# A change to a kernel

A Trainium2 kernel in Tile. Each change is traced through the code before it is run; then its result is given, and at the end why.

## The inputs

From the reference program:

~~~python
D_MODEL = 1024
BATCH = 1
SEQ = 256
DEPTH = 4
N_MIXERS = 3
EPS = 1e-6
D_FF = 2816
CONV_WIDTH = 3
MLA_HEADS = 16
Q_LORA = 256
KV_LORA = 128
QK_NOPE = 64
QK_ROPE = 32
QK_HEAD = QK_NOPE + QK_ROPE
V_HEAD = 64
ROPE_THETA = 10000.0
Q_BLOCK = 128
SG_WIDTH = D_MODEL
SG_GROUPS = 8
SG_CHUNK = 128
N_A = (DEPTH + 2) // 3
N_B = (DEPTH + 1) // 3
N_C = DEPTH // 3
kernel_name = "hybrid_interleaved_macaron_trunk"
_drawn_inputs = setup_inputs
def setup_inputs(seed: int = 0) -> dict:
    key = jax.random.key(seed)
    ks = jax.random.split(key, 24)
    def nrm(k, shape, fan_in):
        return jax.random.normal(k, shape, jnp.float32) * fan_in ** -0.5
    def gain(k, shape):
        return 1.0 + 0.05 * jax.random.normal(k, shape, jnp.float32)
    x = jax.random.normal(ks[0], (BATCH, SEQ, D_MODEL), jnp.float32)
    start = jax.random.randint(ks[1], (BATCH,), 0, 4096, dtype=jnp.int32)
    positions = (start[:, None] + jnp.arange(SEQ, dtype=jnp.int32)[None, :]).astype(jnp.int32)
    return {
        "x": x,
        "positions": positions,
        "norm_g": gain(ks[2], (DEPTH, 3, D_MODEL)),
        "ffn_gate": nrm(ks[3], (DEPTH, 2, D_MODEL, D_FF), D_MODEL),
        "ffn_up": nrm(ks[4], (DEPTH, 2, D_MODEL, D_FF), D_MODEL),
        "ffn_down": nrm(ks[5], (DEPTH, 2, D_FF, D_MODEL), D_FF),
        "conv_w_in": nrm(ks[6], (N_A, D_MODEL, 3 * D_MODEL), D_MODEL),
        "conv_k": nrm(ks[7], (N_A, CONV_WIDTH, D_MODEL), CONV_WIDTH),
        "conv_w_out": nrm(ks[8], (N_A, D_MODEL, D_MODEL), D_MODEL),
        "mla_w_a": nrm(ks[9], (N_B, D_MODEL, Q_LORA + KV_LORA + QK_ROPE), D_MODEL),
        "mla_q_norm": gain(ks[10], (N_B, Q_LORA)),
        "mla_w_uq": nrm(ks[11], (N_B, Q_LORA, MLA_HEADS * QK_HEAD), Q_LORA),
        "mla_kv_norm": gain(ks[12], (N_B, KV_LORA)),
        "mla_w_ukv": nrm(ks[13], (N_B, KV_LORA, MLA_HEADS * (QK_NOPE + V_HEAD)), KV_LORA),
        "mla_q_gain": gain(ks[14], (N_B, QK_HEAD)),
        "mla_k_gain": gain(ks[15], (N_B, QK_HEAD)),
        "mla_w_o": nrm(ks[16], (N_B, MLA_HEADS * V_HEAD, D_MODEL), MLA_HEADS * V_HEAD),
        "sg_w_in": nrm(ks[17], (N_C, D_MODEL, 2 * SG_WIDTH), D_MODEL),
        "sg_v_norm": gain(ks[18], (N_C, SG_WIDTH)),
        "sg_w_s": nrm(ks[19], (N_C, SG_GROUPS, SG_CHUNK, SG_CHUNK), SG_CHUNK),
        "sg_b": 1.0 + 0.1 * jax.random.normal(ks[20], (N_C, SG_GROUPS, SG_CHUNK), jnp.float32),
        "sg_w_out": nrm(ks[21], (N_C, SG_WIDTH, D_MODEL), SG_WIDTH),
    }
def setup_inputs(seed=0):
    import zlib
    import numpy as np
    out = dict(_drawn_inputs(seed))
    spreads = {}
    factors = {'mla_q_norm': 6.496,
     'mla_kv_norm': 4.813,
     'mla_q_gain': 6.925,
     'mla_k_gain': 6.985,
     'sg_v_norm': 12.716,
     'sg_b': 4.614}
    for name, (base, spread) in spreads.items():
        noise = np.random.default_rng([zlib.crc32(name.encode()), seed]).standard_normal(out[name].shape)
        drawn = base * np.exp(spread * noise) if base else spread * noise
        out[name] = __import__('jax').numpy.asarray(drawn.astype(out[name].dtype))
    for name, factor in factors.items():
        out[name] = (out[name] * factor).astype(out[name].dtype)
    return out
~~~

## The kernel

This version passes the check below. Parts that the changes do not touch are left out, as marked.

~~~python
import math
from collections import deque
from contextlib import ExitStack
from fractions import Fraction
import numpy as np
import concourse.bass as bass
import concourse.tile as tile
from concourse import bass_utils, mybir
from concourse._compat import with_exitstack
from concourse.masks import make_identity
F32 = mybir.dt.float32
F32R = mybir.dt.float32r
BF16 = mybir.dt.bfloat16
I32 = mybir.dt.int32
AF = mybir.ActivationFunctionType
ALU = mybir.AluOpType
AX = mybir.AxisListType
PSUM = bass.MemoryType.PSUM
DRAM = bass.MemoryType.DRAM
ET = mybir.EngineType
P = 128
D = 1024
SEQ = 256
NT = SEQ // P
NK = D // P
DFF = 2816
EPS = 1e-6
DEPTH = 4
HEADS = 16
QL, KVL = 256, 128
NOPE, ROPE, VH = 64, 32, 64
QH = NOPE + ROPE
GROUPS = 8
MASKED = -(2.0 ** 100)
UNIT = 1024
N_UNITS = 9
N_RAW = 6
N_SLOTS = 29
N_BIG = 4
N_DRAM = 5
AHEAD = 4
CHAIN_AHEAD = 3
LAG = 4
CLOSE_AT, CLOSE_LAG = 10, 1
H_READ, H_TAKE, SEVENS_READ = 7, 2, 5
SEVENS, RATE, SETUP_RATE = (3, 4), 1.5, 0.8
SEVENS_TAIL = 10
DOWN_TAIL, OUT_TAIL = 12, 4
X_TURN, X_WRITE, X_READ, X_TAKE = 2, 1, 3, 12
IDLE_FIRST, IDLE_DMA, IDLE_PE, IDLE_MLA = 1, 2, 2, 4
K_POOL, K_SUM, K_SCALE, K_TURN, Q_ROPE, Q_TURN, Q_SUM, Q_WAIT = 2, 2, 3, 2, 1, 3, 3, 3
Q_POOL, R_POOL = 2, 0
S_TURN, PV, O_TURN, O_WAIT = (5, 4), 2, 2, (3, 3)
T0_PACE = 2
C_TURN, C_WAIT = 2, 0
U_WAIT = (4, 0)
WARM = (4, 6)
MANUAL = {ET.PE, ET.Activation, ET.DVE, ET.Pool, ET.SP}
FF_CHUNKS = [(c, min(512, DFF - c)) for c in range(0, DFF, 512)]
class Blank:
    def __getattr__(self, _):
        return self
    def __call__(self, *_, **__):
        return self
    def __getitem__(self, _):
        return self
class Weights:
    def __init__(self, nc, raw_pool, pool, matrices, order):
        self.nc, self.raw_pool, self.pool, self.matrices = nc, raw_pool, pool, matrices
        self.rehearsed = order is None
        self.order = order or []
        self.index = {key: n for n, key in enumerate(self.order)}
        self.made = []
        self.half_made = []
        self.loaded = []
        self.held = 0
        self.wanted = 0
    def load(self, upto):
        while len(self.loaded) < min(upto, len(self.order)):
            m, k, n, c0, width, _ = self.order[len(self.loaded)]
            view = self.matrices[m[0]][m[1:]].rearrange("(kt p) n -> p kt n", p=P)[:, k : k + n, c0 : c0 + width]
            raw = self.raw_pool.tile([P, n, width], F32, tag="raw", name=f"raw{len(self.loaded)}")
            self.nc.sync.dma_start(out=raw, in_=view)
            self.loaded.append(raw)
    def make(self):
        u = len(self.made)
        if u == len(self.order):
            return
        _, _, n, _, width, _ = self.order[u]
        self.load(u + 1)
        hi = self.pool.tile([P, n, width], F32R, tag="whi", name=f"whi{u}")
        lo = self.pool.tile([P, n, width], F32R, tag="wlo", name=f"wlo{u}")
        for part in self.parts(u, n):
            self.nc.scalar.activation(hi[:, part], self.loaded[u][:, part], AF.Copy)
        self.made.append((hi, lo, n))
        self.half_made.append((hi, lo, self.loaded[u], u + 1 + N_RAW, self.parts(u, n)))
    def parts(self, u, n):
        return [slice(k, k + 1) for k in range(n)] if u < 2 else [slice(0, n)]
    def complete(self):
        for hi, lo, src, upto, parts in self.half_made:
            for part in parts:
                self.nc.vector.tensor_tensor(out=lo[:, part], in0=src[:, part], in1=hi[:, part].bitcast(F32), op=ALU.subtract)
            self.wanted = max(self.wanted, upto)
        self.half_made.clear()
        self.hold(0)
    def hold(self, by):
        self.held += by
        if not self.held:
            self.load(self.wanted)
    def get(self, key, ahead):
        if self.rehearsed:
            if key not in self.index:
                self.index[key] = len(self.order)
                self.order.append(key)
            return Blank(), Blank(), key[2]
        u = self.index[key]
        for _ in range(2):
            if len(self.made) < min(len(self.order), u + ahead):
                self.make()
        return self.made[u]
@with_exitstack
def trunk(ctx: ExitStack, tc: tile.TileContext, x, positions, norm_g, ffn_gate, ffn_up, ffn_down,
          conv_w_in, conv_k, conv_w_out, mla_w_a, mla_q_norm, mla_w_uq, mla_kv_norm, mla_w_ukv,
          mla_q_gain, mla_k_gain, mla_w_o, sg_w_in, sg_v_norm, sg_w_s, sg_b, sg_w_out, out):
    const = ctx.enter_context(tc.tile_pool(name="const", bufs=1))
    raw_pool = ctx.enter_context(tc.tile_pool(name="raw", bufs=N_RAW))
    sevens_pool = ctx.enter_context(tc.tile_pool(name="sevens", bufs=1))
    w_pool = ctx.enter_context(tc.tile_pool(name="w", bufs=N_UNITS))
    slots = ctx.enter_context(tc.tile_pool(name="slots", bufs=N_SLOTS))
    bigs = ctx.enter_context(tc.tile_pool(name="bigs", bufs=N_BIG))
    small = ctx.enter_context(tc.tile_pool(name="small", bufs=8))
    dram = ctx.enter_context(tc.tile_pool(name="dram", bufs=N_DRAM, space=DRAM))
    banks = ctx.enter_context(tc.tile_pool(name="banks", bufs=8, space=PSUM))
    pools = const, raw_pool, sevens_pool, w_pool, slots, bigs, small, dram, banks
    ins = (x, positions, norm_g, ffn_gate, ffn_up, ffn_down, conv_w_in, conv_k, conv_w_out, mla_w_a, mla_q_norm, mla_w_uq,
           mla_kv_norm, mla_w_ukv, mla_q_gain, mla_k_gain, mla_w_o, sg_w_in, sg_v_norm, sg_w_s, sg_b, sg_w_out, out)
    order = program(Blank(), [Blank()] * len(pools), None, *ins)
    with tc.manual_schedule(engines=MANUAL):
        program(tc.nc, pools, order, *ins)
def program(nc, pools, order, x, positions, norm_g, ffn_gate, ffn_up, ffn_down,
            conv_w_in, conv_k, conv_w_out, mla_w_a, mla_q_norm, mla_w_uq, mla_kv_norm, mla_w_ukv,
            mla_q_gain, mla_k_gain, mla_w_o, sg_w_in, sg_v_norm, sg_w_s, sg_b, sg_w_out, out):
    const, raw_pool, sevens_pool, w_pool, slots, bigs, small, dram, banks = pools
    ids = [0]
    def name(tag):
        ids[0] += 1
        return f"{tag}_{ids[0]}"
    def slot(shape, dtype=F32):
        return slots.tile(shape, dtype, tag="s", name=name("s"))
    def big(shape):
        return bigs.tile(shape, F32, tag="big", name=name("big"))
    def acc():
        return banks.tile([P, 512], F32, tag="bank", name=name("acc"))
    def trp():
        return banks.tile([P, 4, P], F32, tag="bank", name=name("tr"))
    def tiny(n, tag, bufs=4):
        return small.tile([P, n], F32, tag=tag, name=name(tag), bufs=bufs)
    def fixed(shape, tag, dtype=F32):
        return const.tile(shape, dtype, tag=tag, name=tag)
    turn = [0]
    put_off = []
    def later(turns, fn):
        ids[0] += 1
        put_off.append((turn[0] + turns, ids[0], fn))
    def run_due():
        due = sorted(p for p in put_off if p[0] <= turn[0])
        for p in due:
            put_off.remove(p)
        for p in due:
            p[2]()
    matrices = {
        "gate": ffn_gate, "up": ffn_up, "down": ffn_down, "conv_in": conv_w_in, "conv_out": conv_w_out, "w_a": mla_w_a,
        "w_ukv": mla_w_ukv, "w_uq": mla_w_uq, "w_o": mla_w_o, "sg_in": sg_w_in, "sg_out": sg_w_out}
    W = Weights(nc, raw_pool, w_pool, matrices, order)
    in_chain = [False] * NT
# ... lines 176 to 180 left out
    def unit(t, m, k, n, c0, width):
        copy = 0
        if own[t]:
            own[t] -= 1
            copy = 1
        return W.get((m, k, n, c0, width, copy), AHEAD if not any(in_chain) else CHAIN_AHEAD)
    xs = [fixed([P, D], f"x{t}") for t in range(NT)]
    ident = fixed([P, P], "ident")
# ... lines 189 to 193 left out
    C_CONV, C_SGB, C_QN, C_KVN, C_QG, C_KG = 0, 48, 56, 58, 59, 60
    columns = [fixed([P, n], f"columns{i}") for i, n in enumerate(n_rows)]
    rows = [slot([P, P]) for _ in range(2)]
    def make_columns(n):
        tr = trp()
        nc.tensor.transpose(tr[:, 0, : n_rows[n]], rows[n][: n_rows[n]], ident[: n_rows[n], : n_rows[n]])
        nc.vector.tensor_copy(out=columns[n], in_=tr[:, 0, : n_rows[n]])
    def column(at, n=1):
        return columns[1][:, at : at + n]
    def start():
        nc.sync.dma_start(out=xs[0][:, : D // 2], in_=x[0, :P, : D // 2])
        nc.scalar.dma_start(out=rows[0][: n_rows[0]], in_=norm_g.rearrange("i j (k p) -> (i j k) p", p=P))
        nc.sync.dma_start(out=xs[0][:, D // 2 :], in_=x[0, :P, D // 2 :])
        W.load(2)
        for t in range(1, NT):
            nc.sync.dma_start(out=xs[t], in_=x[0, t * P : (t + 1) * P, :])
        if order is not None:
            make_identity(nc, ident)
        nc.gpsimd.memset(neg_half, -0.5)
        nc.gpsimd.memset(half, 0.5)
        nc.vector.tensor_copy(out=ident_r, in_=ident)
        warm = acc()
        scrap = tiny(1, "scrap", 1)
        def warm_up(n):
            for _ in range(n):
                nc.tensor.matmul(warm, lhsT=ident_r, rhs=ident_r.unsqueeze(1).broadcast_to([P, 4, P]), start=True, stop=True)
        warm_up(WARM[0])
        later(3, lambda: warm_up(WARM[1]))
        later(4, lambda: nc.vector.tensor_copy(out=scrap, in_=warm[:, :1]))
        make_columns(0)
        for n in range(2, 5):
            later(n, W.make)
        nc.gpsimd.memset(rows[1], 0.0)
        at = 0
        for src in (conv_k.rearrange("a w (k p) -> (a w k) p", p=P), sg_b[0], mla_q_norm.rearrange("o (k p) -> (o k) p", p=P),
                    mla_kv_norm, mla_q_gain, mla_k_gain):
            nc.gpsimd.dma_start(out=rows[1][at : at + src.shape[0], : src.shape[1]], in_=src)
            at += src.shape[0]
        later(40, lambda: make_columns(1))
        causal = slot([P, P])
        nc.gpsimd.memset(causal, 0.0)
        nc.gpsimd.affine_select(out=causal, in_=causal, compare_op=ALU.is_ge, fill=MASKED, base=0,
                                pattern=[[-1, P]], channel_multiplier=1)
        later(41, lambda: nc.vector.tensor_copy(out=causal_r, in_=causal))
    def split(src, shape):
        hi, lo = slot(shape, F32R), slot(shape, F32R)
        nc.scalar.activation(hi, src, AF.Copy)
        nc.vector.tensor_tensor(out=lo, in0=src, in1=hi.bitcast(F32), op=ALU.subtract)
        return hi, lo
    def transposed(parts):
        tr = trp()
        for n, part in enumerate(parts):
            nc.tensor.transpose(tr[: part.shape[-1], n, :], part, ident)
        return tr
    def lhs_of(src, n):
        tr = transposed([src[:, k * P : (k + 1) * P] for k in range(n)])
        return split(tr[:, :n, :], [P, n, P])
    class Turned:
        def __init__(self, z, n):
            self.n = n
            self.d = dram.tile([4, 32, 4, n, 32], F32, tag="turn", name=name("turn"))
            later(1, lambda: nc.sync.dma_start(out=self.d.rearrange("i a j k b -> (i a) j k b"), in_=z))
        def read(self):
            self.y = (big if self.n > 4 else slot)([P, 4, self.n, 32])
            for j in range(4):
                nc.sync.dma_start(out=self.y[32 * j : 32 * j + 32], in_=self.d[:, :, j].rearrange("i a k b -> a i k b"))
        def take(self, k):
            m = min(4, self.n - k)
            hi, lo = slot([P, m, P], F32R), slot([P, m, P], F32R)
            src = self.y[:, :, k : k + m].rearrange("p i k b -> p k i b")
            nc.scalar.activation(hi.rearrange("p k (i b) -> p k i b", b=32), src, AF.Copy)
            nc.vector.tensor_tensor(out=lo.rearrange("p k (i b) -> p k i b", b=32), in0=src,
                                    in1=hi.bitcast(F32).rearrange("p k (i b) -> p k i b", b=32), op=ALU.subtract)
            return hi, lo
    def products(banks, a, k, w, wk, cols, first, last):
        ah, al, wh, wl = a[0], a[1], w[0], w[1]
        for ps, c in zip(banks, cols):
            nc.tensor.matmul(ps, lhsT=ah[:, k, :], rhs=wh[:, wk, c], start=first, stop=False)
            nc.tensor.matmul(ps, lhsT=ah[:, k, :], rhs=wl[:, wk, c], start=False, stop=False)
        for ps, c in zip(banks, cols):
            nc.tensor.matmul(ps, lhsT=al[:, k, :], rhs=wh[:, wk, c], start=False, stop=last)
    def linear(t, a, m, c0, width, n_kt, ps=None, k0=0, k1=None):
        ps = ps or acc()
        k = k0
        while k < (k1 or n_kt):
            w = unit(t, m, k, UNIT // width, c0, width)
            for j in range(w[2]):
                products([ps[:, :width]], a[(k + j) // 4], (k + j) % 4, w, j, [slice(0, width)], k + j == 0, k + j == n_kt - 1)
            k += w[2]
            if k < n_kt:
                yield
        return ps
    def linear_group(t, a, parts, width, n_kt):
        ps = [acc() for _ in parts]
        for k0 in range(0, n_kt, n_kt // 2):
            for n, (m, c0, done) in enumerate(parts):
                yield from linear(t, a, m, c0, width, n_kt, ps[n], k0, k0 + n_kt // 2)
                if k0:
                    done(ps[n])
                    yield
    def rows_into_x(t, a, m, ks, tail, factor, then):
        ps = [acc(), acc()]
        cols = [slice(0, 512), slice(512, 1024)]
        for n, k in enumerate(ks[: len(ks) - tail]):
            products(ps, a(k), k % 4, unit(t, m, k, 1, 0, D), 0, cols, n == 0, False)
            yield
        for h in range(2):
            for n in range(len(ks) - tail, len(ks), 2):
                k = ks[n]
                w = unit(t, m, k, 2, 512 * h, 512)
                for j in range(2):
                    products([ps[h]], a(k + j), (k + j) % 4, w, j, [cols[0]], n + j == 0, n + j == len(ks) - 1)
                if n < len(ks) - 2:
                    yield
            residual(t, ps[h], h, factor)
            if then is not None:
                prepare_x(t, h, min(X_TAKE, tail) if tail > OUT_TAIL and not h else X_TAKE, *then)
            else:
                (nc.sync, nc.scalar)[h].dma_start(out=out[0, t * P : (t + 1) * P, 512 * h : 512 * h + 512], in_=x_half(t, h))
            if h == 0:
                yield
        in_chain[t] = True
    def power(src, bias, scale, width, tag):
        m = tiny(width, "ms")
        nc.gpsimd.tensor_scalar(m, src, scale, bias, op0=ALU.mult, op1=ALU.add)
        r = tiny(width, tag)
        nc.gpsimd.tensor_tensor(out=r, in0=m, in1=neg_half[:, :width], op=ALU.pow)
        return r
# ... lines 322 to 324 left out
    def square_sum(src):
        ss = tiny(1, "ss", 8)
        junk = slot([P, src.shape[-1]], BF16)
        nc.scalar.activation(junk, src, AF.Square, accum_out=ss)
        return ss
    def square_x(t, h):
        sums_of_x[t][h] = square_sum(x_half(t, h))
    def factor(sums):
        total, m = tiny(1, "total"), tiny(1, "ms")
        nc.gpsimd.tensor_tensor(out=total, in0=sums[0], in1=sums[1], op=ALU.add)
        nc.gpsimd.tensor_scalar(m, total, 1.0 / D, EPS, op0=ALU.mult, op1=ALU.add)
        r, rms = tiny(1, "rstd", 8), tiny(1, "rms", 8)
        nc.gpsimd.tensor_tensor(out=r, in0=m, in1=neg_half[:, :1], op=ALU.pow)
        nc.gpsimd.tensor_tensor(out=rms, in0=m, in1=half, op=ALU.pow)
        return r, rms
    def x_half(t, h):
        return xs[t][:, h * 512 : (h + 1) * 512]
    def residual(t, ps, h, factor):
        part = x_half(t, h)
        if factor == 1.0:
            nc.vector.tensor_tensor(out=part, in0=ps, in1=part, op=ALU.add)
        else:
            nc.vector.scalar_tensor_tensor(out=part, in0=ps, scalar=factor, in1=part, op0=ALU.mult, op1=ALU.add)
    def gain_at(i, which, h):
        g0 = (i * 3 + which) * NK + 4 * h
        return columns[0][:, g0 : g0 + 4]
    def prepare_x(t, h, turns, i, which, halves_by_dma, evened):
        g = gain_at(i, which, h)
        lhs[t][h] = None
        src = x_half(t, h)
        def take(y):
            xg = slot([P, 4, P])
            for k in range(4):
                nc.scalar.activation(xg[:, k, :].rearrange("p (i b) -> p i b", b=32), y[:, :, k], AF.Copy, scale=g[:, k : k + 1])
            lhs[t][h] = split(xg, [P, 4, P]) + (xg,)
        later(1, lambda: square_x(t, h))
        if evened:
            src = slot([P, 512])
            nc.vector.tensor_scalar(src, x_half(t, h), scales[t][0], None, op0=ALU.mult)
        if halves_by_dma[h]:
            turn_half(src, take, turns)
        else:
            later(X_TURN, lambda: turn_by_pe(t, h, g, src))
    def turn_half(src, take, turns):
        z = slot([P, 4, 4, 32])
        nc.vector.transpose(z.rearrange("p j k b -> p k j b"), src.rearrange("p (k j b) -> p k j b", j=4, b=32))
        d = dram.tile([4, 32, 4, 4, 32], F32, tag="xturn", name=name("xturn"))
        y = slot([P, 4, 4, 32])
        def write():
            W.hold(1)
            nc.sync.dma_start(out=d.rearrange("i a j k b -> (i a) j k b"), in_=z)
        def read():
            for j in range(4):
                nc.sync.dma_start(out=y[32 * j : 32 * j + 32], in_=d[:, :, j].rearrange("i a k b -> a i k b"))
            W.hold(-1)
        later(X_WRITE, write)
        later(X_READ, read)
        later(turns, lambda: take(y))
    def turn_by_pe(t, h, g, src):
        tr = transposed([src[:, k * P : (k + 1) * P] for k in range(4)])
        xg = slot([P, 4, P])
        nc.vector.tensor_tensor(out=xg, in0=tr, op=ALU.mult, in1=g.unsqueeze(2).broadcast_to([P, 4, P]))
        lhs[t][h] = split(xg, [P, 4, P]) + (xg,)
    class Lhs:
        def __init__(self, t):
            self.t = t
        def __getitem__(self, h):
            assert lhs[self.t][h] is not None, (self.t, h)
            return lhs[self.t][h]
    def normed(t, idle, evened=False):
        for _ in range(idle):
            yield
        in_chain[t] = False
        r, rms = factor(sums_of_x[t])
        last, scales[t] = scales[t], (r, rms)
        if evened:
            r = tiny(1, "evened", 8)
            nc.gpsimd.tensor_tensor(out=r, in0=scales[t][0], in1=last[1], op=ALU.mult)
        return Lhs(t), r
    def ffn(t, i, j, shared, then):
        with_sevens = i + j > 0
        seven = SEVENS if with_sevens else ()
        a, r = yield from normed(t, IDLE_FIRST if i + j == 0 else (IDLE_DMA, IDLE_PE)[j], with_sevens)
        shared["r", t] = r
        if t == NT - 1 and seven:
            lanes.append(sevens(i, j, seven, shared, blocks_of[i, j]))
        gate, up, down = (("gate", i, j), ("up", i, j), ("down", i, j))
        plain = [n for n in range(len(FF_CHUNKS)) if n not in seven]
        ks = [k for n in plain + list(seven) for k in range(4 * n, 4 * n + FF_CHUNKS[n][1] // P)]
        tail = SEVENS_TAIL if seven else DOWN_TAIL
        full = len(ks) - tail
        hs = [None] * len(FF_CHUNKS)
        sg = [None] * len(FF_CHUNKS)
        z = []
        def gate_done(n, ps):
            w = FF_CHUNKS[n][1]
            sg[n] = slot([P, w])
            nc.scalar.activation(sg[n], ps[:, :w], AF.Silu, scale=r)
        def up_done(n, ps):
            w = FF_CHUNKS[n][1]
            at = plain.index(n)
            if at % 2 == 0:
                nk = sum(FF_CHUNKS[m][1] for m in plain[at : at + 2]) // P
                z[:] = [(big if nk > 4 else slot)([P, 4, nk, 32]), 0, []]
            h = slot([P, w])
            nc.vector.scalar_tensor_tensor(out=h, in0=ps[:, :w], scalar=r, in1=sg[n], op0=ALU.mult, op1=ALU.mult)
# ... lines 431 to 434 left out
            z[2].append((n, k0))
            if at % 2 == 1 or at == len(plain) - 1:
                rec = Turned(z[0], z[1])
                for m, k0 in z[2]:
# ... lines 439 to 452 left out
        def read(n):
            rec, k0 = shared["rec", t, n]
            if k0 == 0:
                rec.read()
        def take(n):
            rec, k0 = shared["rec", t, n]
            hs[n] = rec.take(k0)
# ... lines 460 to 468 left out
        for at, _ in enumerate(body()):
# ... lines 470 to 472 left out
    def follow(turns):
        t = int(turns > lag[0])
        pause[t] += abs(turns - lag[0])
        lag[0] = turns
    blocks_of = {}
    buffers = {"21": 0, "11": 1, "12": 2, "22": 3}
    def next_buffers():
        buffers.update({"11": buffers["21"], "12": buffers["11"], "22": buffers["12"], "21": buffers["22"]})
    def block_of(i, j, n, m, name_, onto=None):
        row, col = int(name_[0]) - 1, int(name_[1]) - 1
        c0 = FF_CHUNKS[n][0] + 256 * col
        view = matrices[m][i, j].rearrange("(kt p) n -> p kt n", p=P)[:, 4 * row : 4 * row + 4, c0 : c0 + 256]
        if onto is not None:
            nc.gpsimd.dma_start(out=onto, in_=view, accum_op=ALU.add)
            return onto
        raw = sevens_pool.tile([P, 4, 256], F32, tag=f"block{buffers[name_]}", name=name("block"))
        nc.gpsimd.dma_start(out=raw, in_=view)
        return raw
    def load_first(i, j, every):
        raws = blocks_of[i, j] = {}
        for n, block in enumerate(("21", "11", "12", "22")):
            def load(block=block):
                raws[block] = block_of(i, j, SEVENS[0], "gate", block)
            later(1 + every * n, load)
    def sevens(i, j, chunks, shared, first):
        (a11, a12), (a21, a22) = lhs[0], lhs[1]
        units = [(n, m) for n in chunks for m in ("gate", "up")]
        raws = [first] + [{} for _ in units[1:]]
        def load(u, *names):
            for name_ in names:
                if u < len(units):
                    raws[u][name_] = block_of(i, j, *units[u], name_)
        forms = {}
        def combine(x, y, op):
            f = slot([P, 4, P])
            nc.vector.tensor_tensor(out=f, in0=x, in1=y, op=op)
            return f
        def high(key, src, pool, shape):
            hi, lo = (pool.tile(shape, F32R, tag=tag, name=name(tag)) for tag in ("whi", "wlo")) if pool else (slot(shape, F32R), slot(shape, F32R))
            nc.scalar.activation(hi, src, AF.Copy)
            forms[key] = hi, lo, src
        def low(key):
            hi, lo, src = forms[key]
            nc.vector.tensor_tensor(out=lo, in0=src, in1=hi.bitcast(F32), op=ALU.subtract)
        forms_of_x = {}
        def form(key, x, y, op):
            forms_of_x[key] = combine(x, y, op)
            return forms_of_x[key]
        def high_x(key):
            high(key, forms_of_x[key], None, [P, 4, P])
        right = ("11", "11", "11", "21", "12", "11", "22")
        added = (None, "12", "22", None, "22", "21", None)
        last = 7 * len(units) - 1
        def sum_of(s):
            u, q = divmod(s, 7)
            if s > last:
                return
            to = raws[u][right[q]]
            if q in (4, 5):
                block_of(i, j, *units[u], added[q], to)
            else:
                nc.vector.tensor_tensor(out=to, in0=to, in1=raws[u][added[q]], op=ALU.add)
        def high_of(s):
            if s <= last:
                high(s, raws[s // 7][right[s % 7]], w_pool, [P, 4, 256])
        s1 = form("s1", a21[2], a22[2], ALU.subtract)
        yield
        yield
        s2 = form("s2", s1, a11[2], ALU.subtract)
        high_x("s1")
        high_of(0)
        yield
        yield
        low("s1")
        form("s3", a11[2], a21[2], ALU.subtract)
        high_x("s2")
        yield
        yield
        low(0)
        sum_of(1)
        sum_of(4)
        high_x("s3")
        yield
        low("s2")
        form("s4", a12[2], s2, ALU.add)
        high_of(1)
        yield
# ... lines 560 to 563 left out
        outs = [None, None]
        def snapshot(ps):
            v = slot([P, 256])
            nc.scalar.activation(v, ps[:, :256], AF.Copy)
            return v
        def add(to, ps, v, op):
            nc.vector.tensor_tensor(out=to, in0=ps[:, :256], in1=v, op=op)
        r = [shared["r", t] for t in range(NT)]
        def gate_halves(y, z, u2, vs):
            def first():
                nc.scalar.activation(vs[1][:, :256], y[:, :256], AF.Silu, scale=r[1])
            def second():
                add(vs[0][:, 256:], z, u2, ALU.subtract)
            def third():
                nc.scalar.activation(vs[1][:, 256:], vs[1][:, 256:], AF.Silu, scale=r[1])
                nc.scalar.activation(vs[0], vs[0], AF.Silu, scale=r[0])
                gates[:] = vs
            return [first, second, third]
        def up_halves(y, z, u2, vs, n, sg):
            def times_gate(t, cols, src):
                nc.vector.scalar_tensor_tensor(out=vs[t][:, cols], in0=src, scalar=r[t], in1=sg()[t][:, cols], op0=ALU.mult, op1=ALU.mult)
            def turn_over(t):
                zt = slot([P, 4, 4, 32])
                nc.vector.transpose(zt.rearrange("p j k b -> p k j b"), vs[t].rearrange("p (k j b) -> p k j b", j=4, b=32))
                shared["rec", t, n] = Turned(zt, 4), 0
            def first():
                times_gate(1, slice(0, 256), y[:, :256])
            def second():
                add(vs[0][:, 256:], z, u2, ALU.subtract)
            def third():
                times_gate(1, slice(256, 512), vs[1][:, 256:])
                turn_over(1)
            def fourth():
                times_gate(0, slice(0, 512), vs[0])
                turn_over(0)
            return [first, second, third, fourth]
        for s in range(last + 1):
            u, q = divmod(s, 7)
            if q == 1:
                v1 = snapshot(y)
            elif q == 3:
                v2 = snapshot(y)
            elif q == 4:
                vs = [slot([P, 512]) for _ in range(NT)]
                add(vs[0][:, :256], x, v1, ALU.add)
            elif q == 5:
                v3 = snapshot(y)
            if s + 1 <= last:
                low(s + 1)
            if (s + 2) % 7 in (1, 2):
                sum_of(s + 2)
            if (s + 2) % 7 == 1:
                sum_of(s + 5)
            if (s + 2) % 7 == 3:
                sum_of(s + 4)
            if q == 3:
                next_buffers()
                load(u + 1, "11")
            if q == 4:
                load(u + 1, "12", "22")
            if q == 5:
                load(u + 1, "21")
            if pending:
                pending.pop(0)()
            yield
            if q == 0:
                y = acc()
            elif q == 1:
                z = acc()
            elif q == 3:
                x = acc()
            ps = (y, z, y, x, y, y, z)[q]
            left = (a11, forms["s1"], forms.get("s2"), a12, forms.get("s3"), a22, forms.get("s4"))
            ah, al, wh, wl = left[q][0], left[q][1], forms[s][0], forms[s][1]
            for k in range(4):
                for n, (f, w) in enumerate(((ah, wh), (ah, wl), (al, wh))):
                    nc.tensor.matmul(ps[:, :256], lhsT=f[:, k, :], rhs=w[:, k, :], start=q in (0, 1, 3) and k + n == 0, stop=k == 3 and n == 2,
                                     skip_group_check=True)
            del forms[s]
            if q == 5:
                add(vs[1][:, 256:], z, v3, ALU.subtract)
            high_of(s + 2)
            if s == 0:
                low("s3")
                high_x("s4")
            if s == 1:
                low("s4")
            if q == 6:
                if u % 2 == 0:
                    pending += gate_halves(y, z, v2, vs)
                else:
                    pending += up_halves(y, z, v2, vs, chunks[u // 2], lambda: gates)
            yield
        while pending:
            pending.pop(0)()
            yield
        follow(LAG)
    def conv(t, i, ia, shared, then):
        a, r = yield from normed(t, IDLE_DMA)
        ms = [None] * 2
        def convolved(j, z):
            zp = transposed([z[:, k * P : (k + 1) * P] for k in range(4)])
            zT = slot([P, 4, P + 2])
            if t == 0:
                nc.vector.memset(zT[:, :, 0:2], 0.0)
            else:
                nc.vector.tensor_copy(out=zT[:, :, 0:2], in_=shared["z", t - 1, j][:, :, P : P + 2])
            nc.scalar.activation(zT[:, :, 2 : P + 2], zp, AF.Copy)
            shared["z", t, j] = zT
            cv = slot([P, 4, P])
            for k in range(4):
                taps = [column(C_CONV + (3 * ia + w) * NK + 4 * j + k) for w in range(3)]
                nc.vector.tensor_scalar(cv[:, k, :], zT[:, k, 0:P], taps[0], None, op0=ALU.mult)
                for w in (1, 2):
                    nc.vector.scalar_tensor_tensor(out=cv[:, k, :], in0=zT[:, k, w : w + P], scalar=taps[w],
                                                   in1=cv[:, k, :], op0=ALU.mult, op1=ALU.add)
            shared["cv", t, j] = cv
        def gated(j, bs):
            bT = transposed([bs[:, k * P : (k + 1) * P] for k in range(4)])
            m = slot([P, 4, P])
            nc.vector.tensor_tensor(out=m, in0=bT, in1=shared["cv", t, j], op=ALU.mult)
            ms[j] = split(m, [P, 4, P])
        cs = [None] * 2
        def c_done(j, ps):
            cs[j] = slot([P, 512])
            nc.scalar.activation(cs[j], ps, AF.Copy, scale=r)
        def h_done(j, ps):
            z = slot([P, 512])
            nc.vector.scalar_tensor_tensor(out=z, in0=ps, scalar=r, in1=cs[j], op0=ALU.mult, op1=ALU.mult)
            later(4, lambda: convolved(j, z))
        def b_done(j, ps):
            bs = slot([P, 512])
            nc.scalar.activation(bs, ps, AF.Copy, scale=r)
            later(3, lambda: gated(j, bs))
        w_in = ("conv_in", ia)
        parts = ((c_done, D), (h_done, 2 * D), (b_done, 0))
        yield from linear_group(t, a, [(w_in, c, lambda ps, f=f: f(0, ps)) for f, c in parts], 512, NK)
# ... lines 701 to 708 left out
    def prepare_spatial(ic):
        def load():
            for j in range(2):
                g = slot([P, 512])
                nc.gpsimd.dma_start(out=g, in_=sg_v_norm[ic, 512 * j : 512 * j + 512].partition_broadcast(P))
                sg_gain.append(g)
                ws = slot([P, 4, P])
                nc.gpsimd.dma_start(out=ws, in_=sg_w_s[ic, 4 * j : 4 * j + 4].rearrange("g t s -> t g s"))
                later(10 + j, lambda j=j, ws=ws: mask(j, ws))
        def mask(j, ws):
            wm = slot([P, 4, P])
            nc.gpsimd.affine_select(out=wm, in_=ws, compare_op=ALU.is_ge, fill=0.0, base=0,
                                    pattern=[[0, 4], [-1, P]], channel_multiplier=1)
            later(6, lambda: turn_over(j, wm))
        def turn_over(j, wm):
            tr = transposed([wm[:, k, :] for k in range(4)])
            sg_wT[j] = slot([P, 4, P])
            nc.scalar.activation(sg_wT[j], tr, AF.Copy)
# ... lines 727 to 729 left out
        vs, sums = [], []
        def v_done(v):
            vv = slot([P, 512])
            nc.scalar.activation(vv, v, AF.Gelu_apprx_tanh, scale=r)
            vs.append(vv)
            sums.append(square_sum(vv))
            if len(vs) == 2:
                rv.append(factor(sums)[0])
                for j in range(2):
                    later(3 + j, lambda j=j: normal(j))
# ... lines 740 to 742 left out
        def normal(j):
            vn = slot([P, 512])
            nc.vector.scalar_tensor_tensor(out=vn, in0=vs[j], scalar=rv[0], in1=sg_gain[j], op0=ALU.mult, op1=ALU.mult)
            later(2, lambda: mix(j, vn))
        def mix(j, vn):
            mp = acc()
            for k in range(4):
                nc.tensor.matmul(mp[:, k * P : (k + 1) * P], lhsT=sg_wT[j][:, k, :], rhs=vn[:, k * P : (k + 1) * P],
                                 start=True, stop=True)
            mx = slot([P, 4, P])
            nc.vector.tensor_tensor(out=mx, in0=mp.rearrange("p (k n) -> p k n", n=P), op=ALU.add,
                                    in1=column(C_SGB + 4 * j, 4).unsqueeze(2).broadcast_to([P, 4, P]))
            mixed[j] = mx
        def gated(j, m):
            ms[j] = lhs_of(m, 4)
        us = [None] * 2
        def u_done(j, ps):
            us[j] = slot([P, 512])
            nc.scalar.activation(us[j], ps, AF.Gelu_apprx_tanh, scale=r)
            later(U_WAIT[j], lambda: u_mixed(j))
        def u_mixed(j):
            m = slot([P, 512])
            nc.vector.tensor_tensor(out=m, in0=us[j], in1=mixed[j].rearrange("p k n -> p (k n)"), op=ALU.mult)
            later(2, lambda: gated(j, m))
# ... lines 767 to 775 left out
    def prepare_rope():
        eng = nc.gpsimd
        H = ROPE // 2
        inv_freq = const.tile([P, H], F32, tag="inv_freq", name="inv_freq")
# ... lines 780 to 782 left out
        pos_i = const.tile([P, NT], I32, tag="pos_i", name="pos_i")
        nc.gpsimd.dma_start(out=pos_i, in_=positions[0].rearrange("(t p) -> p t", p=P), allow_slow_non_contiguous=True)
        pos = const.tile([P, NT], F32, tag="pos", name="pos")
        eng.tensor_copy(out=pos, in_=pos_i)
        n_el = NT * H
        def t_():
            return small.tile([P, n_el], F32, tag="rope", name=name("rope"), bufs=12)
# ... lines 790 to 792 left out
        MAGIC = 1.5 * 2.0 ** 23
        def rounded(src, scale):
            y = t_()
            eng.tensor_scalar(y, src, scale, MAGIC, op0=ALU.mult, op1=ALU.add)
            z = t_()
            eng.tensor_scalar(z, y, MAGIC, None, op0=ALU.subtract)
            return z
        def fma(a, c, b):
            y = t_()
            eng.tensor_scalar(y, a, float(c), None, op0=ALU.mult)
            z = t_()
            eng.tensor_tensor(out=z, in0=y, in1=b, op=ALU.add)
            return z
# ... lines 806 to 811 left out
        PI_F = Fraction("3.14159265358979323846264338327950288419716939937510582097494459")
# ... lines 813 to 836 left out
        LIM = 3.1415925
        def wrapped(src, offset):
            y = t_()
            eng.tensor_scalar(y, src, offset, 1.0, op0=ALU.add, op1=ALU.mult)
            k = rounded(y, 1.0 / two_pi)
            y = fma(k, -float(p1), y)
            y = fma(k, -float(p2), y)
            z = t_()
            eng.tensor_scalar(z, y, LIM, -LIM, op0=ALU.min, op1=ALU.max)
            return z
        return wrapped(th, 0.0), wrapped(th, math.pi / 2)
    def prepare_mla(ib):
        H = ROPE // 2
        got = {}
        def angles():
            nc.gpsimd.tensor_tensor(out=qk_gain, in0=column(C_QG + ib), in1=column(C_KG + ib), op=ALU.mult)
            nc.gpsimd.memset(qk_gain[NOPE:QH], 1.0)
            for n, src in (("q", mla_q_gain), ("k", mla_k_gain)):
                got[n] = fixed([P, ROPE], n + "_pe")
                nc.gpsimd.dma_start(out=got[n], in_=src[ib, NOPE:].partition_broadcast(P))
            got["angles"] = prepare_rope()
        def circular():
            for n, src in zip(("sin", "cos"), got["angles"]):
                got[n] = fixed([P, NT, H], n)
                nc.scalar.activation(got[n].rearrange("p t h -> p (t h)"), src, AF.Sin)
        def fill():
            halves = (slice(0, H), slice(H, ROPE))
            for n in "qk":
                cc, ss = tables[n]
                for t in range(NT):
                    for h in range(2):
                        nc.gpsimd.tensor_tensor(out=cc[:, t, halves[h]], in0=got["cos"][:, t, :], in1=got[n][:, halves[h]], op=ALU.mult)
                        nc.gpsimd.tensor_tensor(out=ss[:, t, halves[h]], in0=got["sin"][:, t, :], in1=got[n][:, halves[1 - h]], op=ALU.mult)
                    nc.gpsimd.tensor_scalar(ss[:, t, :H], ss[:, t, :H], -1.0, None, op0=ALU.mult)
# ... lines 871 to 873 left out
    def rope_into(dst, src, table, t, n):
        H = ROPE // 2
        cc, ss = table
        u, v = (small.tile([P, n, ROPE], F32, tag=f"ro{n}", name=name("ro"), bufs=4) for _ in range(2))
        eng = (nc.vector, nc.gpsimd)[R_POOL]
        eng.tensor_tensor(out=u[:, :, :H], in0=src[:, :, H:], in1=ss[:, t, :H].unsqueeze(1).broadcast_to([P, n, H]), op=ALU.mult)
        eng.tensor_tensor(out=u[:, :, H:], in0=src[:, :, :H], in1=ss[:, t, H:].unsqueeze(1).broadcast_to([P, n, H]), op=ALU.mult)
        nc.vector.tensor_tensor(out=v, in0=src, in1=cc[:, t, :].unsqueeze(1).broadcast_to([P, n, ROPE]), op=ALU.mult)
        nc.vector.tensor_tensor(out=dst, in0=v, in1=u, op=ALU.add)
    def mla(t, i, ib, shared, then):
# ... lines 884 to 889 left out
        for _ in range(C_TURN):
# ... lines 891 to 904 left out
        for _ in range(1 + C_WAIT):
# ... lines 906 to 924 left out
        def reduced(ss, sq):
            if sq is not None:
                nc.vector.tensor_reduce(out=ss, in_=sq, axis=AX.X, op=ALU.add)
            return ss
        def keys(b, w):
            ps = acc()
            products([ps], c, 0, w, 0, [slice(512 * (b % 2), 512 * (b % 2) + 512)], True, True)
            kv = slot([P, 4, NOPE + VH])
            nc.scalar.activation(kv, ps.rearrange("p (h d) -> p h d", d=NOPE + VH), AF.Copy, scale=rkv)
            kv_parts.append(kv)
            sq = head_squares(kv, NOPE, K_POOL)
            later(K_SUM, lambda: keys_sum(kv, sq))
        def keys_sum(kv, sq):
            ss = reduced(*sq)
            m = tiny(4, "msk")
            nc.gpsimd.tensor_scalar(m, ss, 1.0 / QH, base, op0=ALU.mult, op1=ALU.add)
            rk = tiny(4, "rk")
            nc.gpsimd.tensor_tensor(out=rk, in0=m, in1=neg_half, op=ALU.pow)
            later(K_SCALE, lambda: keys_scaled(kv, rk))
        def keys_scaled(kv, rk):
            kn = slot([P, 4, QH])
            nc.vector.tensor_tensor(out=kn[:, :, :NOPE], in0=kv[:, :, :NOPE],
                                    in1=rk.unsqueeze(2).broadcast_to([P, 4, NOPE]), op=ALU.mult)
            nc.vector.tensor_tensor(out=kn[:, :, NOPE:], in0=kr.unsqueeze(1).broadcast_to([P, 4, ROPE]),
                                    in1=rk.unsqueeze(2).broadcast_to([P, 4, ROPE]), op=ALU.mult)
            later(K_TURN, lambda: keys_turned(kn))
        def keys_turned(kn):
            tr = transposed([kn[:, k, :] for k in range(4)])
            y = slot([QH, 4, P])
            nc.scalar.activation(y, tr[:QH], AF.Copy)
            kT.append(y)
        def queries(b, w):
            ps = acc()
            for k in range(2):
                products([ps[:, :384]], c, 1 + k, w, k, [slice(0, 384)], k == 0, k == 1)
            q = slot([P, 4, QH])
            nc.scalar.activation(q, ps[:, :384].rearrange("p (h d) -> p h d", d=QH), AF.Copy, scale=rq)
            sq = head_squares(q, QH, Q_POOL)
            later(Q_ROPE, lambda: rope_into(q[:, :, NOPE:], q[:, :, NOPE:], tables["q"], t, 4))
            later(Q_SUM, lambda: queries_sum(b, sq))
            later(Q_TURN, lambda: queries_turned(q))
        def queries_sum(b, sq):
            ss = reduced(*sq)
            m = tiny(4, "msk")
            nc.gpsimd.tensor_scalar(m, ss, QH * EPS, None, op0=ALU.add)
            nc.gpsimd.tensor_tensor(out=fs[:, 4 * b : 4 * b + 4], in0=m, in1=neg_half, op=ALU.pow)
        def queries_turned(q):
            tr = transposed([q[:, k, :] for k in range(4)])
            y = slot([QH, 4, P])
            nc.scalar.activation(y, tr[:QH], AF.Copy, scale=qk_gain[:QH])
            qT.append(y)
# ... lines 976 to 983 left out
        for _ in range(Q_WAIT):
# ... lines 985 to 1009 left out
        def values(h0, p):
            b8 = h0 // 8
            if h0 % 8 == 0:
                banks[b8] = acc()
            ops = banks[b8]
            tr = transposed([p[:, i, kb, :] for i in range(per) for kb in range(n_kb)])
            pT = slot([P, 4, P])
            nc.vector.tensor_copy(out=pT, in_=tr)
            later(PV, lambda: times_v(h0, pT, ops))
# ... lines 1019 to 1029 left out
                nc.vector.tensor_tensor(out=o, in0=ops.rearrange("p (h d) -> p h d", d=VH),
                                        in1=rs.unsqueeze(2).broadcast_to([P, 8, VH]), op=ALU.mult)
                later(O_TURN, lambda: finish(b8, o))
        def finish(b8, o):
            os_[b8] = lhs_of(o.rearrange("p h d -> p (h d)"), 4)
        if t == 0:
            load_first(i, 1, 4)
        for h0 in range(0, HEADS, per):
            p = scores(h0)
            later(S_TURN[t], lambda h0=h0, p=p: values(h0, p))
            for _ in range(1 if t else T0_PACE):
                yield
        for _ in range(O_WAIT[t]):
            yield
        yield from rows_into_x(t, lambda k: os_[k // 4], ("w_o", ib), range(NK), OUT_TAIL, 1.0, then)
    kinds = {"ffn": (ffn, None), "conv": (conv, None), "mla": (mla, prepare_mla), "spatial": (spatial, prepare_spatial)}
    blocks = []
    counts = [0, 0, 0]
    for i in range(DEPTH):
        kind = i % 3
        blocks += [("ffn", i, 0), (("conv", "mla", "spatial")[kind], i, counts[kind]), ("ffn", i, 1)]
        counts[kind] += 1
    shareds = [{} for _ in blocks]
    def stream(t):
        for h in range(2):
            yield
            turn_by_pe(t, h, gain_at(0, 0, h), x_half(t, h))
            later(1, lambda h=h: square_x(t, h))
        for n, (kind, i, j) in enumerate(blocks):
            if t == 0 and n + 1 < len(blocks):
                prepare = kinds[blocks[n + 1][0]][1]
                if prepare:
                    prepare(blocks[n + 1][2])
            then = None
            if n + 1 < len(blocks):
                next_kind, next_i, next_j = blocks[n + 1]
                if next_kind == "ffn":
                    then = (next_i, 2 * next_j, (n % 3 == 2, True), True)
                else:
                    then = (next_i, 1, (True, next_kind != "mla"), False)
            yield from kinds[kind][0](t, i, j, shareds[n], then)
    start()
    streams = [stream(t) for t in range(NT)]
    live = [True] * NT
    def advance(t):
        W.complete()
        live[t] = next(streams[t], "end") != "end"
        turn[0] += 1
        run_due()
        if lanes:
            beside()
    def beside():
        if not all(half_ is not None for tile_ in lhs for half_ in tile_):
            return
        credit[0] += RATE if started[0] else SETUP_RATE
        while lanes and credit[0] >= 1:
            credit[0] -= 1
            if next(lanes[0], "end") == "end":
                lanes.pop()
                credit[0], started[0] = 0.0, False
    for _ in range(LAG):
# ... lines 1091 to 1097 left out
    while put_off:
        turn[0] += 1
        run_due()
    return W.order
_INS = ["x", "positions", "norm_g", "ffn_gate", "ffn_up", "ffn_down", "conv_w_in", "conv_k", "conv_w_out",
        "mla_w_a", "mla_q_norm", "mla_w_uq", "mla_kv_norm", "mla_w_ukv", "mla_q_gain", "mla_k_gain", "mla_w_o",
        "sg_w_in", "sg_v_norm", "sg_w_s", "sg_b", "sg_w_out"]
_OUT = (1, SEQ, D)
def kernel(**inputs):
# ... lines 1107 to 1109 left out
    for name in _INS:
        a = np.ascontiguousarray(inputs[name])
        arrays[f"in_{name}_dram"] = a
        args.append(nc.dram_tensor(f"in_{name}_dram", a.shape, mybir.dt.from_np(a.dtype), kind="ExternalInput").ap())
    args.append(nc.dram_tensor("out_dram", _OUT, F32, kind="ExternalOutput").ap())
# ... lines 1115 to 1119 left out
~~~

## The check

Each version is built for the chip and then run in the instruction-level simulator with its race detector on. The run must end, and the outputs must be finite and agree with the reference within bounds. A version can fail by a data race, a semaphore race, a deadlock, NaN or inf, wrong values, a read of memory that it has not written, or a refusal by the build. The simulator fills memory that was never written with NaN and refuses most reads of bytes that still belong to an earlier tile. Tile gives a tile its slot at its first write; tiles of one tag take their slots in the order in which the code first writes them, while other ready work may be reordered; a deadlock over slots is found when the kernel is built. The race detector takes semaphore waits and drains, with what follows from them, as order. Queue order serves between TensorE's matmuls and transposes, except in the row-tile case below; on another engine it does not order a compute instruction's write after an earlier compute instruction's read, whatever the distance. It also counts as data races, when nothing orders them, two engines on one PSUM bank and 32-partition quadrant, reads included; two matmuls from different row tiles of one tiling mode into one bank and quadrant; and two Pool instructions in which different Q7 cores both read or both write the same 16 partitions, the cores being counted from each operand's start partition. A wait on an engine's compute instruction covers its earlier compute instructions. Most reads of SBUF or PSUM bytes last written under another tensor's name are refused, padding included.

## Change 1, to the kernel above

~~~diff
--- before.py
+++ after.py
@@ -80,7 +80,8 @@
             m, k, n, c0, width, _ = self.order[len(self.loaded)]
             view = self.matrices[m[0]][m[1:]].rearrange("(kt p) n -> p kt n", p=P)[:, k : k + n, c0 : c0 + width]
             raw = self.raw_pool.tile([P, n, width], F32, tag="raw", name=f"raw{len(self.loaded)}")
-            self.nc.sync.dma_start(out=raw, in_=view)
+            for part in self.parts(len(self.loaded), n):
+                self.nc.sync.dma_start(out=raw[:, part], in_=view[:, part])
             self.loaded.append(raw)
     def make(self):
         u = len(self.made)
@@ -91,7 +92,10 @@
         hi = self.pool.tile([P, n, width], F32R, tag="whi", name=f"whi{u}")
         lo = self.pool.tile([P, n, width], F32R, tag="wlo", name=f"wlo{u}")
         for part in self.parts(u, n):
-            self.nc.scalar.activation(hi[:, part], self.loaded[u][:, part], AF.Copy)
+            if self.order[u][0][0] == "w_uq":
+                self.nc.vector.tensor_copy(out=hi[:, part], in_=self.loaded[u][:, part])
+            else:
+                self.nc.scalar.activation(hi[:, part], self.loaded[u][:, part], AF.Copy)
         self.made.append((hi, lo, n))
         self.half_made.append((hi, lo, self.loaded[u], u + 1 + N_RAW, self.parts(u, n)))
     def parts(self, u, n):
@@ -103,6 +107,11 @@
             self.wanted = max(self.wanted, upto)
         self.half_made.clear()
         self.hold(0)
+    def complete_first_part(self):
+        if self.half_made:
+            hi, lo, src, _, parts = self.half_made[0]
+            part = parts.pop(0)
+            self.nc.vector.tensor_tensor(out=lo[:, part], in0=src[:, part], in1=hi[:, part].bitcast(F32), op=ALU.subtract)
     def hold(self, by):
         self.held += by
         if not self.held:
@@ -203,6 +212,7 @@
     def start():
         nc.sync.dma_start(out=xs[0][:, : D // 2], in_=x[0, :P, : D // 2])
         nc.scalar.dma_start(out=rows[0][: n_rows[0]], in_=norm_g.rearrange("i j (k p) -> (i j k) p", p=P))
+        W.load(1)
         nc.sync.dma_start(out=xs[0][:, D // 2 :], in_=x[0, :P, D // 2 :])
         W.load(2)
         for t in range(1, NT):
@@ -380,10 +390,12 @@
         later(X_WRITE, write)
         later(X_READ, read)
         later(turns, lambda: take(y))
-    def turn_by_pe(t, h, g, src):
+    def turn_by_pe(t, h, g, src, between=None):
         tr = transposed([src[:, k * P : (k + 1) * P] for k in range(4)])
         xg = slot([P, 4, P])
         nc.vector.tensor_tensor(out=xg, in0=tr, op=ALU.mult, in1=g.unsqueeze(2).broadcast_to([P, 4, P]))
+        if between:
+            between()
         lhs[t][h] = split(xg, [P, 4, P]) + (xg,)
     class Lhs:
         def __init__(self, t):
@@ -528,7 +540,7 @@
             if s > last:
                 return
             to = raws[u][right[q]]
-            if q in (4, 5):
+            if q == 4:
                 block_of(i, j, *units[u], added[q], to)
             else:
                 nc.vector.tensor_tensor(out=to, in0=to, in1=raws[u][added[q]], op=ALU.add)
@@ -606,16 +618,15 @@
             elif q == 4:
                 vs = [slot([P, 512]) for _ in range(NT)]
                 add(vs[0][:, :256], x, v1, ALU.add)
+                vz = snapshot(z)
             elif q == 5:
-                v3 = snapshot(y)
+                nc.vector.tensor_tensor(out=vs[1][:, 256:], in0=vz, in1=y[:, :256], op=ALU.subtract)
             if s + 1 <= last:
                 low(s + 1)
             if (s + 2) % 7 in (1, 2):
                 sum_of(s + 2)
             if (s + 2) % 7 == 1:
                 sum_of(s + 5)
-            if (s + 2) % 7 == 3:
-                sum_of(s + 4)
             if q == 3:
                 next_buffers()
                 load(u + 1, "11")
@@ -640,9 +651,9 @@
                     nc.tensor.matmul(ps[:, :256], lhsT=f[:, k, :], rhs=w[:, k, :], start=q in (0, 1, 3) and k + n == 0, stop=k == 3 and n == 2,
                                      skip_group_check=True)
             del forms[s]
-            if q == 5:
-                add(vs[1][:, 256:], z, v3, ALU.subtract)
             high_of(s + 2)
+            if (s + 3) % 7 == 5:
+                sum_of(s + 3)
             if s == 0:
                 low("s3")
                 high_x("s4")
@@ -1039,6 +1050,9 @@
             later(S_TURN[t], lambda h0=h0, p=p: values(h0, p))
             for _ in range(1 if t else T0_PACE):
                 yield
+    def first_unit():
+        W.make()
+        W.complete_first_part()
         for _ in range(O_WAIT[t]):
             yield
         yield from rows_into_x(t, lambda k: os_[k // 4], ("w_o", ib), range(NK), OUT_TAIL, 1.0, then)
@@ -1053,7 +1067,7 @@
     def stream(t):
         for h in range(2):
             yield
-            turn_by_pe(t, h, gain_at(0, 0, h), x_half(t, h))
+            turn_by_pe(t, h, gain_at(0, 0, h), x_half(t, h), first_unit if t + h == 0 else None)
             later(1, lambda h=h: square_x(t, h))
         for n, (kind, i, j) in enumerate(blocks):
             if t == 0 and n + 1 < len(blocks):
~~~

### Trace

1. The diff in order.
 - `load`: a raw tile's load splits into `parts` DMAs; tag "raw".
 - `make`: "w_uq" units take `hi` by `nc.vector.tensor_copy`; tag "whi".
 - New `complete_first_part`: one `lo` part; pops the parts list.
 - `start`: `W.load(1)` is issued earlier.
 - `turn_by_pe`: gains a `between` callback.
 - `sum_of`: only q 4 uses the accumulating DMA; q 5 is a vector add on block tiles.
 - `sevens` loop: `vz = snapshot(z)` at q 4; the difference moves ahead of product 5; `v3` goes.
 - `sum_of` for q 5 moves to the end of the trip where `(s + 3) % 7 == 5`.
 - `def first_unit():` is inserted between the `for h0` loop of `mla` and its `O_WAIT` loop.
 - `stream` passes `first_unit` for t + h == 0.

2. Loads. For u = 0 and 1, `parts` returns n one-row slices; later units get `slice(0, n)`. Do the slices cover the tile? `range(n)` covers rows 0..n-1 of `[P, n, width]`, and `view` has the same rows. In the rehearsal `self.order` is still empty in `start`, so `load` does nothing there. `W.load(1)` then `W.load(2)` appends units 0 and 1 once each, because the loop tests `len(self.loaded)`. Every byte that `make` reads is written.

3. The w_uq copy. Is a VectorE fp32-to-float32r write legal here? `nc.vector.tensor_copy(out=ident_r, in_=ident)` is a VectorE copy whose result feeds matmuls in the same way, and both operands are SBUF. `lo` is then `src - hi` on the same engine, with Tile supplying the wait. The residual is taken from the actual `hi`, so hi + lo keeps the value.

4. Sevens arithmetic. Bank y receives products 0, 2, 4, 5; z receives 1, 6; x receives 3. At the q 5 pre-matmul step the old code snapshotted y (products 0, 2, 4), and later formed z - v3 while z held product 1. The new code snapshots z at q 4, also product 1, and forms `vz - y[:, :256]` before product 5 is issued. The values agree, and only one tensor input is PSUM, which fits the one-PSUM-input limit that the Trainium skill's PSUM page gives for VectorE. Product 5 writes y after that read; Tile adds the wait.

5. The q 5 sum. It runs at s % 7 == 2, after `high_of(s + 2)`. Could it alter block "11" before form 2 is done with it? `high_of(2)` was issued at s = 0 and `low(2)` at s = 1, both earlier. Could block "21" be overwritten first? `next_buffers(); load(u + 1, "11")` comes at q 3, one trip later, so the sum reads first. `high_of(5)` follows at s = 3. A middle unit, s = 9, gives `sum_of(12)`, q 5 of unit 1, in the same relation. For the last unit of four, s = 23 gives 26, below `last` = 27. This closes.

6. The `first_unit` hunk, by indentation. The lines read:
 `    def first_unit():`
 `        W.make()`
 `        W.complete_first_part()`
 `        for _ in range(O_WAIT[t]):`
 `            yield`
 `        yield from rows_into_x(t, lambda k: os_[k // 4], ("w_o", ib), ...)`
 `def` stands at four spaces, the level of `def mla`. The `O_WAIT` loop and `rows_into_x`, at eight spaces, were the end of `mla`; they now belong to `first_unit`. `mla` ends after its `h0` loop. Does that raise an error? `first_unit` contains `yield`, so `between()` only creates a generator, which nothing advances. `W.make()`, `complete_first_part` and the free names `t`, `os_`, `ib` there are never evaluated. The early make is simply lost, and `later(n, W.make)` still makes three units.

7. What `mla` loses. `rows_into_x` held the w_o product, `residual`, the `prepare_x` calls for the next block and `in_chain[t] = True`. So after block 4 the attention output never reaches `xs`, and `lhs[t][h]` is not reset or rebuilt. Is there an assertion that stops it? `Lhs.__getitem__` asserts not None, and `lhs[t]` still holds the tuples made for `mla`, so it passes. `ffn` (1, 1) therefore runs on the old operands, without the evening scale, while `normed(..., evened=True)` still multiplies by `last[1]`. If the run reached the end, the values would be wrong: attention dropped, gain and scale mismatched.

8. Does it reach the end? The stale tuples stay live. Each `lhs[t][h]` is `split(xg) + (xg,)`: three "s" slots, hence 3 × 2 halves × 2 row tiles = 12 of `N_SLOTS = 29`. Their last use used to be the early projections of `mla`; now it is in `ffn` (1, 1), whose gate and up products read hi and lo, and in `sevens`, which reads `a11[2]`, `a12[2]`, `a21[2]` and `a22[2]` and the hi/lo pairs. `sevens` is appended only when t == NT - 1 enters the ffn, so tile 0's six slots also stay held through tile 1's attention.

9. Slots of attention in tile 1. `keys` makes a kv slot and a kT slot per four heads: 4 + 4 per row tile. Tile 1 attends over both row tiles, so 8 kT and 8 kv would be live, with 4 qT: 20. The bodies of `scores` and `times_v` are left out; that they read kT and kv is inferred from the lists filled by `keys` and `keys_turned`. Each `p` waits `S_TURN[1]` = 4 turns, adding a few, then pT and o. The normal peak is thus about 26 to 29. Adding 12 gives 32 before any p and about 38 with them, above 29.

10. Could the extra demand just wait? All engines are in `MANUAL`, so each engine's instructions keep program order. A new "s" tile's first write waits for a release; the releases of the 12 stale tiles need ffn matmuls that come after the attention matmuls on TensorE; those need the waiting tile. That is a cycle over slots, found while the kernel is built. Without the kv readers, 8 + 4 + 12 + a few p + pT, o and tile 0's own ffn slots still presses on 29.

11. Weighing. The truncation of `mla` is certain, so wrong values would be certain in a completed run. The slot cycle comes first in time, at build, and rests on a count well over 29, though some readers are unprinted. The sevens and load changes close. The forecast is a slot deadlock at the build, with wrong values as the fallback.

Verdict before the run: it deadlocks (chance of passing: 2 in 100).

### Result

The version deadlocked.

~~~text
DeadlockException: Deadlock detected!
Tile s_1046_6761 (needed by I-6762, InstTensorTensor from kernel.py::957) is waiting for a slot of tag 's' of pool 'slots' (bufs=29); all of that tag's slots are held by s_1011_6677, s_1018_6697, s_1025_6715, s_1033_6729, s_1035_6736, s_1042_6756, s_1044_6759, s_885_6302, s_886_6307, s_887_6308, s_893_6344, s_894_6346, s_895_6347, s_896_6362, s_897_6367, s_898_6368, s_910_6403, s_911_6405, s_912_6406, s_921_6475, s_922_6476, s_939_6522, s_948_6550, s_956_6567, s_964_6585, s_965_6586, s_984_6624, s_991_6637, s_994_6644.
Tile raw215_6809 (needed by I-6810, InstDMACopy from kernel.py::84) is waiting for a slot of tag 'raw' of pool 'raw' (bufs=6); all of that tag's slots are held by raw209_6445, raw210_6529, raw211_6531, raw212_6576, raw213_6691, raw214_6750.
If the tiles on a line above must be live at the same time, raise bufs= for their tag or give some of them another tag.
  line 1129, in kernel: with tile.TileContext(nc) as tc:
~~~

## Trying a fix

Steps 6 and 8 found it: `s_1046_6761` needs a 30th `s` slot while 29 tiles, likely including the stale `lhs` tuples, hold `bufs=29`; `raw215_6809` waits behind six raw tiles. Repair: end `mla` with its `O_WAIT` loop and `rows_into_x`, then define `first_unit` plainly.

~~~diff
--- before.py
+++ after.py
@@ -1051,10 +1051,10 @@
             for _ in range(1 if t else T0_PACE):
                 yield
+        for _ in range(O_WAIT[t]):
+            yield
+        yield from rows_into_x(t, lambda k: os_[k // 4], ("w_o", ib), range(NK), OUT_TAIL, 1.0, then)
     def first_unit():
         W.make()
         W.complete_first_part()
-        for _ in range(O_WAIT[t]):
-            yield
-        yield from rows_into_x(t, lambda k: os_[k // 4], ("w_o", ib), range(NK), OUT_TAIL, 1.0, then)
     kinds = {"ffn": (ffn, None), "conv": (conv, None), "mla": (mla, prepare_mla), "spatial": (spatial, prepare_spatial)}
     blocks = []
~~~

`mla` again delivers its output and rebuilds `lhs`, so the old tuples' last uses precede attention. `first_unit` now runs: with three deferred makes, four units exist by turn 4, under `N_UNITS` 9 and `N_RAW` 6; `complete` takes the remaining parts. The rehearsal's order is still empty at that call. The new VectorE copy and the q 5 sum keep code order. The remaining risk is a fault that the build stop hid. Chance of passing: 91 in 100.

The patched version passed the check.

The run confirms that the patched version, not run on a chip, builds and passes. The patch cures the fault: `mla` gets back its `O_WAIT` loop and `rows_into_x`, and `first_unit` becomes a plain function that makes unit 0 early. It gives up no part of the change. The load split and the `w_uq` copy passed only together, so neither is proven alone. The try's count of four units leaves out the makes of `W.get`: if the first `unit` call of the ffn falls in turn 4, as the printed yields suggest (part of `ffn` is left out), a fifth unit exists by then, still under `N_UNITS`.

## Why change 1 failed

The rule that decides the case comes from the check and the message: a tile needs a free slot of its tag at its first write, and the build finds the deadlock. `MANUAL` names ET.DVE and ET.PE, so a waiting VectorE write cannot let the later readers pass. Before the change, the ending of `mla` replaced the operands, and the old hi and lo tiles could go after its projections. Those projections stand in left-out lines of `mla`, so that they come before the attention is inferred.

On a chip. The build stops while the instructions are being ordered, so no program exists and nothing reaches a chip.

The trace in hindsight. The forecast was right. Step 6 decided it, by reading the indentation; step 8's 12 stale slots fit the message, though its names do not say which tiles they are.

Step 10 is false at "the releases of the 12 stale tiles need ffn matmuls": 8 (hi and lo) end at matmuls, while the 4 xg tiles end at `combine` in `sevens`, on VectorE. Step 8 is false in two details: "Their last use used to be the early projections of `mla`" holds for hi and lo only, since the printed code last reads xg in `split`; and `sevens` as printed does not read the hi and lo of `a21`, which the gate and up products of `ffn` read.

Step 9's totals (20, 26 to 29, 32, 38) rest on the left-out `scores` and `times_v` and were not tested. It omits the `kn` slots of `keys_scaled`; counted from the printed line numbers, `kernel.py::957` is the first write of a `kn`, so the tile that waits is one of them. That the build stopped with all 29 slots held settles step 10's doubt whether the demand could simply wait.

The wrong values of step 7 were not run; the patched version lacks that fault, because `rows_into_x` is back in `mla`.

To carry over. When a change inserts a `def` inside an existing function, check by indentation which function owns the lines that follow. If an ending that replaces operands is lost, count how many slots their later readers now hold.
